# A change to a kernel

A Trainium2 kernel in Tile. Each change is traced through the code before it is run; then its result is given, and at the end why.

## The inputs

From the reference program:

~~~python
D_MODEL = 1024
BATCH = 1
SEQ = 256
DEPTH = 1
HEAD_DIM = 64
HEADS_DIFF = 4
HEADS_MOBA = 8
N_HEADS_TOTAL = HEADS_DIFF + HEADS_MOBA
DIFF_WIDTH = HEADS_DIFF * 2 * HEAD_DIM
MOBA_WIDTH = HEADS_MOBA * HEAD_DIM
MIX_WIDTH = DIFF_WIDTH + MOBA_WIDTH
IN_PROJ_WIDTH = 3 * MIX_WIDTH
DIFF_Q_BLOCK = 128
MOBA_BLOCK = 256
MOBA_TOPK = 3
MOBA_Q_CHUNK = 16
NUM_BUCKETS = 32
MAX_DISTANCE = 2048
N_GROUPS = 4
EXPERTS_PER_GROUP = 8
N_EXPERTS = N_GROUPS * EXPERTS_PER_GROUP
EXPERTS_PER_TOKEN = 2
EXPERT_HIDDEN = 256
DISPATCH_CHUNK = 256
RMS_EPS = 1e-6
NEG_INF = -1e30
kernel_name = 'hybrid_diffattn_moba_hier_moe'
_drawn_inputs = setup_inputs
def setup_inputs(seed: int = 0) -> dict:
    key = jax.random.key(seed)
    ks = jax.random.split(key, 20)
    f32 = jnp.float32
    def nrm(k, shape, scale):
        return jax.random.normal(k, shape, f32) * scale
    def gain(k, shape):
        return 1.0 + 0.05 * jax.random.normal(k, shape, f32)
    return {
        'x': nrm(ks[0], (BATCH, SEQ, D_MODEL), 1.0),
        'norm1_g': gain(ks[1], (DEPTH, D_MODEL)),
        'w_in': nrm(ks[2], (DEPTH, D_MODEL, IN_PROJ_WIDTH), D_MODEL ** -0.5),
        'diff_q_g': gain(ks[3], (DEPTH, HEAD_DIM)),
        'diff_k_g': gain(ks[4], (DEPTH, HEAD_DIM)),
        'lambda_q1': nrm(ks[5], (DEPTH, HEAD_DIM), 0.1),
        'lambda_k1': nrm(ks[6], (DEPTH, HEAD_DIM), 0.1),
        'lambda_q2': nrm(ks[7], (DEPTH, HEAD_DIM), 0.1),
        'lambda_k2': nrm(ks[8], (DEPTH, HEAD_DIM), 0.1),
        'diff_sub_g': gain(ks[9], (DEPTH, 2 * HEAD_DIM)),
        'moba_q_g': gain(ks[10], (DEPTH, HEAD_DIM)),
        'moba_k_g': gain(ks[11], (DEPTH, HEAD_DIM)),
        'rel_bias': nrm(ks[12], (NUM_BUCKETS, N_HEADS_TOTAL), 0.5),
        'w_out': nrm(ks[13], (DEPTH, MIX_WIDTH, D_MODEL), MIX_WIDTH ** -0.5),
        'norm2_g': gain(ks[14], (DEPTH, D_MODEL)),
        'router_group': nrm(ks[15], (DEPTH, D_MODEL, N_GROUPS), D_MODEL ** -0.5),
        'router_expert': nrm(ks[16], (DEPTH, N_GROUPS, D_MODEL, EXPERTS_PER_GROUP), D_MODEL ** -0.5),
        'w_gate': nrm(ks[17], (DEPTH, N_EXPERTS, D_MODEL, EXPERT_HIDDEN), D_MODEL ** -0.5),
        'w_up': nrm(ks[18], (DEPTH, N_EXPERTS, D_MODEL, EXPERT_HIDDEN), D_MODEL ** -0.5),
        'w_down': nrm(ks[19], (DEPTH, N_EXPERTS, EXPERT_HIDDEN, D_MODEL), EXPERT_HIDDEN ** -0.5),
    }
def setup_inputs(seed=0):
    import zlib
    import numpy as np
    out = dict(_drawn_inputs(seed))
    spreads = {}
    factors = {'lambda_q1': 8.0, 'moba_q_g': 3.675, 'moba_k_g': 3.434}
    for name, (base, spread) in spreads.items():
        noise = np.random.default_rng([zlib.crc32(name.encode()), seed]).standard_normal(out[name].shape)
        drawn = base * np.exp(spread * noise) if base else spread * noise
        out[name] = __import__('jax').numpy.asarray(drawn.astype(out[name].dtype))
    for name, factor in factors.items():
        out[name] = (out[name] * factor).astype(out[name].dtype)
    return out
~~~

## The kernel

This version passes the check below. Parts that the changes do not touch are left out, as marked.

~~~python
from contextlib import ExitStack
import numpy as np
import concourse.bass as bass
import concourse.tile as tile
from concourse import mybir
from concourse._compat import with_exitstack
F32 = mybir.dt.float32
F32R = mybir.dt.float32r
BF16 = mybir.dt.bfloat16
I32 = mybir.dt.int32
U32 = mybir.dt.uint32
AF = mybir.ActivationFunctionType
ALU = mybir.AluOpType
AX = mybir.AxisListType
PSUM = bass.MemoryType.PSUM
DRAM = bass.MemoryType.DRAM
P = 128
S = 256
D = 1024
NC = S // P
KC = D // P
HD = 64
E = 32
HID = 256
CAP = 32
EPS = 1e-6
LAMBDA_INIT = 0.8 - 0.6 * float(np.exp(-0.3 * 0))
RING = 16
SPLIT = 4
LATE, LATE2 = 4, 2
SLOTS = RING + LATE + LATE2
CUTS = (0,256,512,768,896,1024)
OVER_E = 28
ROWS_Q = 4
A_COLS = {}
_n = 0
for _name, _w in (("ident", P), ("g1", KC), ("gq", 2), ("gk", 2), ("sub", 1), ("g2", KC), ("g2p", KC),
                  ("iota", E), ("iota1", CAP), ("tri", P), ("router", KC * 40), ("lam", 4 * HD)):
    A_COLS[_name] = (_n, _n + _w)
    _n += _w
A_KEPT, A_LAM = A_COLS["tri"][0], A_COLS["lam"][0]
NB = 384
@with_exitstack
def hybrid_layer_kernel(ctx: ExitStack, tc: tile.TileContext, x, xt, w_in, w_out, w_gate, w_up, w_down, smalls, relb, out):
    nc = tc.nc
    ring = ctx.enter_context(tc.tile_pool(name="ring", bufs=RING))
    per = ctx.enter_context(tc.tile_pool(name="per", bufs=1))
    dram = ctx.enter_context(tc.tile_pool(name="dram", bufs=1, space=DRAM))
    sm = per.tile([P, A_KEPT], F32, name="sm")
    x2 = per.tile([P, NC, D], F32, name="x2")
    rstd = per.tile([P, NC], F32, name="rstd")
    neglam = per.tile([P, 1], F32, name="neglam")
    def col(name, i=None):
        a, b = A_COLS[name]
        return sm[:, a:b] if i is None else sm[:, a + i : a + i + 1]
    ident = col("ident")
    nc.scalar.preload_act_table_set("natural_log_exp_and_others")
    head = A_COLS["gq"][0]
    nc.sync.dma_start(sm[:, :head], smalls[:, :head])
    zeros = per.tile([P, P], BF16, name="zeros")
    nc.vector.memset(zeros, 0.0)
    def rows4(w, r0, c0):
        return w[r0 : r0 + 512, c0 : c0 + 512].rearrange("(k p) f -> p k f", p=P)
    units = []
    for c0 in (0, 512, 1024, 1536, 2048, 2560):
        for hf in range(2):
            units.append((rows4(w_in, hf * 512, c0), 4, 1))
    for grp in range(2):
        for nh in range(2):
            units.append((rows4(w_out, grp * 512, nh * 512), 4, 1))
    place = {e: [0, 0, 0] for e in range(E)}
    def expert_unit(e, i):
        src = (w_gate, w_up, w_down)[i][e]
        place[e][i] = len(units)
        if i < 2:
            units.append((src.rearrange("(p k) f -> p k f", p=P), KC, 1))
        else:
            units.append((src.rearrange("(k p) f -> p k f", p=P), 2, 1))
    for e in range(E):
        expert_unit(e, 0)
# ... lines 81 to 87 left out
    tiles = []
    early = {"units": 2}
    used = {"ring": [], "late": [], "late2": []}
    size = {"ring": RING, "late": LATE, "late2": LATE2}
    pools = {"ring": ring}
    LATE_AT = (30, 31, 32, 33)
    def home(j):
        if j >= 16 + SLOTS:
            return home(j - SLOTS)
        if j in LATE_AT:
            return "late"
        return "late2" if j >= 16 + RING + LATE else "ring"
    def fill(i, limit=len(units)):
        while len(tiles) < limit:
            j = len(tiles)
            h = home(j)
            if h not in pools:
                return
            cap = size[h] - (3 if h == "ring" and over_at - RING <= i < over_at else 0)
            if len(used[h]) >= cap and used[h][len(used[h]) - cap] >= i:
                return
            src, k, parts = units[j]
            t = pools[h].tile([P, 2048], F32, name=f"u{j}", tag=h)
            tv = t.rearrange("p (k f) -> p k f", k=k)
            for q in range(parts):
                if j == 0:
                    ks = slice(q * k // parts, (q + 1) * k // parts)
                    nc.sync.dma_start(tv[:, ks], src[:, ks])
                    xt_load(2, 4) if q == 0 else xt_load(4, 8)
                elif j < len(units) - 1:
                    nc.sync.dma_start(tv, src)
                else:
                    for a, b in zip(CUTS, CUTS[1:]):
                        nc.sync.dma_start(tv[:, :, a:b], src[:, :, a:b])
            tiles.append(t)
            used[h].append(j)
    def unit(i, low=None):
        fill(i if low is None else low, max(i + 1, early["units"]))
        return tiles[i]
    def rms_scale(ss, n, width, out_ap, pool):
        v = pool.tile([P, width], F32, name="rv", tag="rv", bufs=2)
        nc.vector.tensor_scalar(v, ss, 1.0 / n, EPS, op0=ALU.mult, op1=ALU.add)
        y0 = pool.tile([P, width], F32, name="ry", tag="ry", bufs=2)
        nc.scalar.activation(y0, v, AF.Ln)
        nc.scalar.activation(y0, y0, AF.Exp, scale=-0.5)
        t = pool.tile([P, width], F32, name="rt", tag="rt", bufs=2)
        nc.vector.tensor_tensor(t, y0, y0, op=ALU.mult)
        nc.vector.tensor_tensor(t, t, v, op=ALU.mult)
        nc.vector.tensor_scalar(t, t, -0.5, 1.5, op0=ALU.mult, op1=ALU.add)
        nc.vector.tensor_tensor(out_ap, y0, t, op=ALU.mult)
    def keep_warm(n, tag):
        if n:
            t = ps.tile([P, 512], F32, name="warm", tag=tag)
        for _ in range(n):
            nc.tensor.matmul(t, zeros, zeros.unsqueeze(1).broadcast_to([P, 4, P]), start=True, stop=True)
    mix = ExitStack()
    work = ExitStack()
    pm = work.enter_context(tc.tile_pool(name="pm", bufs=1, side="right"))
    ps = ctx.enter_context(tc.tile_pool(name="ps", bufs=2, space=PSUM))
    with ExitStack() as att:
        pq = att.enter_context(tc.tile_pool(name="pq", bufs=1))
        tiny = att.enter_context(tc.tile_pool(name="tiny", bufs=4))
        pa = att.enter_context(tc.tile_pool(name="pa", bufs=1))
        pw = att.enter_context(tc.tile_pool(name="pw", bufs=2))
        pd = att.enter_context(tc.tile_pool(name="pd", bufs=1))
        pb = att.enter_context(tc.tile_pool(name="pb", bufs=2))
        xhs = [p.tile([P, KC // 2, S], F32R, name="xh") for p in (pd, pm)]
        xls = [p.tile([P, KC // 2, S], F32R, name="xl") for p in (pd, pm)]
        qT = pq.tile([P, 4, S], F32, name="qT")
        kT = pq.tile([P, 4, S], F32, name="kT")
        rb = pb.tile([33, 12 + NB], F32, name="rb", tag="bias", bufs=3)
        rsb = pb.tile([12, NB], F32, name="rsb", tag="bias", bufs=3)
        rdr = dram.tile([12, NB], F32, name="rdr")
        gks = tiny.tile([P, 2], F32, name="gks", tag="gks", bufs=1)
        gsub = tiny.tile([P, 1], F32, name="gsub", tag="gsub", bufs=1)
        state = {}
        xts = [t.rearrange("p k t -> p (k t)") for t in (qT, kT)]
        def xt_load(a, b):
            half, j = divmod(a, KC // 2)
            nc.sync.dma_start(xts[half][:, j * S : (j + b - a) * S], xt[:, a * S : b * S])
        def x_split(k):
            half, j = divmod(k, KC // 2)
            src = xts[half][:, j * S : (j + 1) * S]
            h = xhs[half][:, j, :]
            nc.scalar.activation(h, src, AF.Copy, scale=col("g1", k))
            nc.vector.scalar_tensor_tensor(xls[half][:, j, :], src, col("g1", k), h.bitcast(F32),
                                           op0=ALU.mult, op1=ALU.subtract)
        def x_norm():
            for c in range(NC):
                sq = pa.tile([P, D], F32, name="sq", tag="vt")
                ss = tiny.tile([P, 1], F32, name="ss", tag="ss")
                nc.scalar.activation(sq, x2[:, c, :], AF.Square, accum_out=ss)
                rms_scale(ss, D, 1, rstd[:, c : c + 1], tiny)
        def scalars():
            lsc = tiny.tile([P, HD], F32, name="lsc", tag="lsc", bufs=1)
            ls = tiny.tile([P, 2], F32, name="ls", tag="ls", bufs=1)
            for i in range(2):
                a = i * 2 * HD
                nc.vector.tensor_tensor(lsc, lam[:, a : a + HD], lam[:, a + HD : a + 2 * HD], op=ALU.mult)
                nc.vector.tensor_reduce(ls[:, i : i + 1], lsc, axis=AX.X, op=ALU.add)
            nc.scalar.activation(ls, ls, AF.Exp)
            nc.vector.scalar_tensor_tensor(neglam, ls[:, 1:2], -LAMBDA_INIT, ls[:, 0:1], op0=ALU.add, op1=ALU.subtract)
            nc.vector.scalar_tensor_tensor(gks, col("gq"), HD**-0.5, col("gk"), op0=ALU.mult, op1=ALU.mult)
            nc.vector.tensor_scalar(gsub, col("sub"), 1.0 - LAMBDA_INIT, None, op0=ALU.mult)
        def bias_table():
            pb = ps.tile([P, 512], F32, name="pb", tag="tr")
            nc.tensor.matmul(pb[:12, :NB], rb[:, :12], rb[:, 12:], start=True, stop=True)
            nc.vector.tensor_copy(rsb, pb[:12, :NB])
            nc.sync.dma_start(rdr, rsb)
        def bias_loads():
            state["bias"] = [bias_tile(h0, nc.sync) for h0 in (0, 2, 4)]
        def bias_tile(h0, eng):
            t = pb.tile([P, 2, 256], F32, name="bias", tag="bias", bufs=3)
            src = bass.AP(tensor=rdr.tensor, offset=rdr.offset + h0 * NB, ap=[[1, P], [NB, 2], [1, 256]])
            eng.dma_start(t, src)
            return t
        def stage(u, k):
            raw = unit(u)[:, k * 512 : (k + 1) * 512]
            hi = pm.tile([P, 512], F32R, name="hi", tag="hi", bufs=SPLIT)
            lo = pm.tile([P, 512], F32R, name="lo", tag="lo", bufs=SPLIT)
            nc.scalar.activation(hi, raw, AF.Copy)
            (nc.gpsimd if u * 4 + k in (0,3,) else nc.vector).tensor_tensor(lo, raw, hi.bitcast(F32), op=ALU.subtract)
            return hi, lo
        def product_calls(hls, c, k0, first, last, pp, cols=slice(0, 512)):
            pp = pp[:, : cols.stop - cols.start]
            for kk, (hi, lo) in enumerate(hls):
                half, k = divmod(k0 + kk, KC // 2)
                ah = xhs[half][:, k, c * P : (c + 1) * P]
                al = xls[half][:, k, c * P : (c + 1) * P]
                for i, (a, w) in enumerate(((ah, hi), (al, hi), (ah, lo))):
                    yield lambda a=a, w=w, kk=kk, i=i: nc.tensor.matmul(
                        pp, a, w[:, cols], start=first and kk == 0 and i == 0, stop=last and kk == len(hls) - 1 and i == 2)
        def products(*args):
            for call in product_calls(*args):
                state["mm"] = call()
        def new_pp():
            return [ps.tile([P, 512], F32, name="pp", tag="pp") for _ in range(NC)]
        def post_qk(pps, g):
            ss = tiny.tile([P, NC, 8], F32, name="ssq", tag="ssq")
            raws = []
            for c in range(NC):
                raw = pb.tile([P, 8, HD], F32, name="qk", tag="qk", bufs=2)
# ... lines 230 to 234 left out
            for c in range(NC):
                sq = ps.tile([P, 512], F32, name="sq", tag="lg")
                nc.scalar.activation(sq, raws[c].rearrange("p h d -> p (h d)"), AF.Square)
                nc.vector.tensor_reduce(ss[:, c, :], sq.rearrange("p (h d) -> p h d", h=8), axis=AX.X, op=ALU.add)
            r = tiny.tile([P, NC, 8], F32, name="rq", tag="rq")
# ... lines 240 to 243 left out
        def heads_transposed(raws, dst, gscale):
            for c in range(NC):
                pt = ps.tile([P, 512], F32, name="pt", tag="tr")
                flat = raws[c].rearrange("p h d -> p (h d)")
                for j in range(4):
                    nc.tensor.transpose(pt[:, j * P : (j + 1) * P], flat[:, j * P : (j + 1) * P], ident)
                nc.scalar.activation(
                    dst[:, :, c * P : (c + 1) * P], pt.rearrange("p (j t) -> p j t", j=4), AF.Copy,
                    scale=1.0 if gscale is None else gscale)
        def post_v(pps):
            state["vt"] = dst = pa.tile([P, NC, 512], F32, name="vt", tag="vt")
            for c in range(NC):
                nc.scalar.activation(dst[:, c, :], pps[c], AF.Copy, scale=rstd[:, c : c + 1])
        def backward(ap):
            (ps_, pn), (_, n_) = ap.ap
            return bass.AP(tensor=ap.tensor, offset=ap.offset + n_ - 1, ap=[[ps_, pn], [-1, n_]])
        def step_a(g, hp):
            bt = state["bias"][hp // 2 if g == 0 else 2 + hp]
            lgs = [ps.tile([P, 512], F32, name="lg", tag="lg") for _ in range(2)]
            n = pw.tile([P, 2, 384], F32, name="n", tag="n", bufs=2)
# ... lines 264 to 270 left out
            for c in range(NC):
                nk = (c + 1) * P
                cs = slice(c * P, c * P + nk)
                mn = tiny.tile([P, 2], F32, name="mn", tag="mn")
                s = tiny.tile([P, 2], F32, name="s", tag="s")
# ... lines 276 to 281 left out
                rr = tiny.tile([P, 2], F32, name="rr", tag="rr")
# ... lines 283 to 286 left out
                else:
                    nc.vector.tensor_copy(state["rinv"][:, c, hp : hp + 1], rr[:, 0:1])
                    f = tiny.tile([P, 1], F32, name="f", tag="f")
                    nc.vector.scalar_tensor_tensor(f, s[:, 0:1], neglam, rr[:, 1:2], op0=ALU.mult, op1=ALU.mult)
                    nc.vector.scalar_tensor_tensor(n[:, 0, cs], n[:, 1, cs], f, n[:, 0, cs], op0=ALU.mult, op1=ALU.add)
        def step_b(g, hp):
            for m in range(1 if g == 0 else 2):
                pt = ps.tile([P, 512], F32, name="pt", tag="tr")
                for i in range(3):
                    nc.tensor.transpose(pt[:, i * P : (i + 1) * P], state[("n", g, hp)][:, m, i * P : (i + 1) * P], ident)
                w = pw.tile([P, 384], F32, name="wT", tag="wT", bufs=4)
                if m == 0:
                    nc.scalar.activation(w, pt[:, :384], AF.Copy)
                else:
                    nc.vector.tensor_copy(w, pt[:, :384])
                state[("wT", g, hp, m)] = w
        def step_c(g, hp):
# ... lines 304 to 310 left out
            at = ps.tile([P, 512], F32, name="at", tag="av")
# ... lines 312 to 321 left out
        def begin():
            state["av"] = [ps.tile([P, 512], F32, name="av", tag="av") for _ in range(NC)]
            state["rinv"] = tiny.tile([P, NC, 4], F32, name="rinv", tag="rinv")
        def finish():
            r = state["rinv"]
            r2 = tiny.tile([P, NC, 4], F32, name="r2", tag="r2")
            ss = tiny.tile([P, NC, 4], F32, name="ssa", tag="ssa")
            yt = pa.tile([P, NC, 512], F32, name="y", tag="vt")
# ... lines 330 to 336 left out
                nc.vector.tensor_reduce(ss[:, c, :], state["av"][c].rearrange("p (h d) -> p h d", h=4), axis=AX.X, op=ALU.add)
# ... lines 338 to 341 left out
        def transposed():
            for c in range(NC):
                flat = state["y"][c].rearrange("p h d -> p (h d)")
                pt = ps.tile([P, 512], F32, name="pt", tag="tr")
                for j in range(4):
                    nc.tensor.transpose(pt[:, j * P : (j + 1) * P], flat[:, j * P : (j + 1) * P], ident)
                pv = pt.rearrange("p (j t) -> p j t", j=4)
                h = xhs[0][:, :, c * P : (c + 1) * P]
                l = xls[0][:, :, c * P : (c + 1) * P]
                nc.scalar.activation(h, pv, AF.Copy, scale=gsub)
                nc.vector.scalar_tensor_tensor(l, pv, gsub, h.bitcast(F32), op0=ALU.mult, op1=ALU.subtract)
# ... lines 353 to 361 left out
        lam = pw.tile([P, 2, 384], F32, name="n", tag="n", bufs=2).rearrange("p m t -> p (m t)")[:, : 4 * HD]
        nc.sync.dma_start(lam, smalls[:, A_LAM : A_LAM + 4 * HD])
        def all_units():
            early["units"] = len(units)
        def attention(g, hp):
            return lambda: step_a(g, hp), lambda: step_b(g, hp), lambda: step_c(g, hp)
        (a0, b0, c0), (a1, b1, c1), (a2, b2, c2), (a3, b3, c3) = [attention(0, hp) for hp in range(4)]
        (d0, e0, f0), (d1, e1, f1), (d2, e2, f2), (d3, e3, f3) = [attention(1, hp) for hp in range(4)]
        def more_bias():
            state["bias"].append(bias_tile(2 * len(state["bias"]), nc.gpsimd))
# ... lines 372 to 379 left out
        def staged(i):
            for j in range(2 * i + SPLIT - 2, 2 * i + SPLIT):
                if j < 64:
                    ahead.append(stage(j // 4, j % 4))
            return [ahead.pop(0) for _ in range(2)]
# ... lines 385 to 410 left out
        for nh in range(2):
# ... lines 412 to 421 left out
    pools["late"] = ctx.enter_context(tc.tile_pool(name="late", bufs=LATE, reuse_waits="tile"))
    xq = ctx.enter_context(tc.tile_pool(name="xq", bufs=1, reuse_waits="tile"))
    x2q = xq.tile([P, NC, KC, P], F32, name="x2q")
    rt = ctx.enter_context(tc.tile_pool(name="rt", bufs=1, reuse_waits="tile"))
    ss2 = rt.tile([P, NC, 3], F32, name="ss2")
    xr = mix.enter_context(tc.tile_pool(name="xr", bufs=1, reuse_waits="tile"))
    tr = xr.tile([P, A_LAM - A_KEPT], F32, name="tr")
    nc.gpsimd.dma_start(tr, smalls[:, A_KEPT:A_LAM])
    tri = xr.tile([P, P], BF16, name="tri")
# ... lines 431 to 434 left out
    pls = [ps.tile([P, 512], F32, name="pl", tag="lg") for _ in range(NC)]
    sel = [{} for _ in range(NC)]
    def small(name, w, dt=F32, pool=None, tag=None, bufs=2):
        return (pool or rt).tile([P, w], dt, name=name, tag=tag or name, bufs=bufs)
    def added(c, n0, n, pp):
        for h in range(0, n, 256):
            dst = x2[:, c, n0 + h : n0 + h + 256]
            nc.vector.tensor_tensor(dst, dst, pp[:, h : h + 256], op=ALU.add)
            a = (n0 + h) // KC
            nc.gpsimd.tensor_copy(x2q[:, c, :, a : a + 256 // KC], dst.rearrange("t (p k) -> t k p", k=KC))
    def turned(c, n0, n, m):
        calls, xTs = [], []
        for h in range(n // m):
            pt = ps.tile([P, 512], F32, name="pt", tag="tr")[:, :m]
            src = x2[:, c, n0 + h * m : n0 + (h + 1) * m]
            dst = xr.tile([P, 2, P], F32, name="xT", tag="xT", bufs=3)
            def call(j, src=src, pt=pt, dst=dst, h=h):
                r = nc.tensor.transpose(pt[:, j * P : (j + 1) * P], src[:, j * P : (j + 1) * P], ident)
                if j == m // P - 1:
                    flat = dst.rearrange("p j t -> p (j t)")[:, :m]
                    if h == 1:
                        nc.vector.tensor_copy(flat, pt)
                    else:
                        nc.scalar.activation(flat, pt, AF.Copy)
                return r
# ... lines 460 to 463 left out
    def routed(c, n0, xTs):
        for j, (xT, i) in enumerate(xTs):
            k = n0 // P + j
            yield lambda k=k, xT=xT, i=i: nc.tensor.matmul(
                pls[c][:, :40], xT[:, i, :], rw[:, k, :], start=k == 0, stop=k == KC - 1)
    def squared(c, n0, n, pp, part):
        nc.scalar.activation(pp[:, :n], x2[:, c, n0 : n0 + n], AF.Square, accum_out=ss2[:, c, part : part + 1])
    def in_order(*calls):
        for call in calls:
            with tc.issue_after(state["mm"].ins):
                state["mm"] = call()
    def select(c):
        pl, d = pls[c], sel[c]
        gm, gi, pen = small("gm", 8), small("gi", 8, U32, xr), small("pen", 4, F32, xr)
        Lm, em, ei = small("Lm", E, F32, None, "t32", 3), small("em", 8), small("ei", 8, U32, xr)
        oh, mb = small("oh", 2 * E, BF16).rearrange("p (i e) -> p i e", i=2), small("mb", E, F32, None, "t32", 3)
        nc.vector.max(gm, pl[:, 32:40])
        nc.vector.max_index(gi, gm, pl[:, 32:40])
        nc.vector.tensor_tensor(pen, gi[:, 0:1].broadcast_to([P, 4]), col("iota")[:, 0:4], op=ALU.not_equal)
        nc.vector.scalar_tensor_tensor(
            Lm.rearrange("p (g e) -> p g e", g=4), pen.unsqueeze(2).broadcast_to([P, 4, 8]), -1.0e30,
            pl[:, 0:32].rearrange("p (g e) -> p g e", g=4), op0=ALU.mult, op1=ALU.add)
        nc.vector.max(em, Lm)
        nc.vector.max_index(ei, em, Lm)
        nc.vector.tensor_tensor(oh, ei[:, 0:2].unsqueeze(2).broadcast_to([P, 2, E]),
                                col("iota").unsqueeze(1).broadcast_to([P, 2, E]), op=ALU.is_equal)
        d["oh"] = oh
        prk = pl[:, 64 : 64 + E]
        in_order(*[lambda c2=c2, i=i: nc.tensor.matmul(
            prk, tri if c2 == c else ones, sel[c2]["oh"][:, i, :], start=c2 == 0 and i == 0, stop=c2 == c and i == 1)
            for c2 in range(c + 1) for i in range(2)])
        nc.vector.tensor_tensor(mb, oh[:, 0, :], oh[:, 1, :], op=ALU.add)
        nc.vector.scalar_tensor_tensor(R1[:, c, :], prk, 1.0, mb, op0=ALU.add, op1=ALU.mult)
        d.update(gm=gm, em=em)
    def token_scale(c):
        sst = small("sst", 1)
        nc.vector.tensor_tensor(sst, ss2[:, c, 0:1], ss2[:, c, 1:2], op=ALU.add)
        if c == 1:
            nc.vector.tensor_tensor(sst, sst, ss2[:, c, 2:3], op=ALU.add)
        rms_scale(sst, D, 1, rstd[:, c : c + 1], rt)
    def weights(c):
        r2, d = rstd[:, c : c + 1], sel[c]
        gm, em, oh = d["gm"], d["em"], d["oh"]
        ngm, gs, ge, ee, w1, w2 = (small(n, w, F32, ew) for n, w in (
            ("ngm", 2), ("gs", 1), ("ge", 4), ("ee", 1), ("w1", 1), ("w2", 1)))
        wa = small("wa", E, F32, None, "t32", 3)
        nc.vector.scalar_tensor_tensor(ngm[:, 0:1], gm[:, 0:1], -1.0, r2, op0=ALU.mult, op1=ALU.mult)
        nc.vector.scalar_tensor_tensor(ngm[:, 1:2], em[:, 0:1], -1.0, r2, op0=ALU.mult, op1=ALU.mult)
        nc.scalar.activation(ge, pls[c][:, 32:36], AF.Exp, bias=ngm[:, 0:1], scale=r2, accum_out=gs)
        nc.scalar.activation(ee, em[:, 1:2], AF.Exp, bias=ngm[:, 1:2], scale=r2)
        nc.vector.tensor_scalar(w1, ee, 1.0, gs, op0=ALU.add, op1=ALU.mult)
        nc.vector.reciprocal(w1, w1)
        nc.vector.tensor_tensor(w2, w1, ee, op=ALU.mult)
        nc.vector.tensor_scalar(wa, oh[:, 1, :], w2, None, op0=ALU.mult)
        nc.vector.scalar_tensor_tensor(W[:, c, :], oh[:, 0, :], w1, wa, op0=ALU.mult, op1=ALU.add)
    u = 16
    G = 4
    x2p = x2.rearrange("t c (p k) -> t c k p", k=KC)
    g2p = A_COLS["g2p"][0]
    def places(g, c):
        p = ew.tile([P, G, CAP], F32, name="Pm", tag="Pm", bufs=2)
        r = R1[:, c, g * G : (g + 1) * G].unsqueeze(2).broadcast_to([P, G, CAP])
        it = col("iota1").unsqueeze(1).broadcast_to([P, G, CAP])
        nc.vector.tensor_tensor(p, r, it, op=ALU.is_equal)
        ps_ = ew.tile([P, G * CAP], F32, name="Ps", tag="Ps", bufs=2)
        state["ps"] = nc.vector.tensor_scalar(ps_, p.rearrange("p g s -> p (g s)"), rstd[:, c : c + 1], None, op0=ALU.mult)
        return p, ps_
    def gathered(st, q4, pg, a, b):
        state["xe"] = nc.vector.tensor_tensor(
            st["xe"][:, q4 * 4 : q4 * 4 + 4, a:b], pg.rearrange("p (j t) -> p j t", j=4)[:, :, a:b],
            sm[:, g2p + q4 * 4 : g2p + q4 * 4 + 4].unsqueeze(2).broadcast_to([P, 4, b - a]), op=ALU.mult)
    def prep(g):
        st = {"g": g}
        st["P"] = [places(g, c) for c in range(NC)]
        st["xe"] = ew.tile([P, KC, G * CAP], F32, name="xe", tag="xe", bufs=1)
        for q4 in range(2):
            pg = ps.tile([P, 512], F32, name="pg", tag="tr")
            for j in range(4):
                for c in range(NC):
                    pe(nc.tensor.matmul(pg[:, j * P : (j + 1) * P], x2q[:, c, q4 * 4 + j, :], st["P"][c][1],
                                        start=c == 0, stop=c == NC - 1))
            gathered(st, q4, pg, 0, P)
        return st
    def weighted(st):
        g = st["g"]
        pt = ps.tile([P, 512], F32, name="ptr", tag="tr")
        for c in range(NC):
            q = st["P"][c][1].rearrange("p (g s) -> p g s", g=G)
            nc.vector.tensor_tensor(q, st["P"][c][0],
                                    W[:, c, g * G : (g + 1) * G].unsqueeze(2).broadcast_to([P, G, CAP]), op=ALU.mult)
            pe(nc.tensor.transpose(pt[:, c * P : (c + 1) * P], q.rearrange("p g s -> p (g s)"), ident))
        if g < E // G - 1:
            st["pT"] = ex.tile([P, S], F32, name="pT", tag="pT")
            st["o"] = ex.tile([P, D], F32, name="oG", tag="oG")
        else:
            t = pools["late"].tile([P, 2048], F32, name="oL", tag="late")
            st["o"], st["pT"] = t[:, :D], t[:, D : D + S]
        nc.scalar.activation(st["pT"], pt[:, :S], AF.Copy)
    def pe(call):
        state["mm"] = tc.keep_in_program_order(call)
    def half(e, st, i, low):
        j0 = (e % G) * CAP
        t = unit(place[e][i], low)
        wv = t.rearrange("p (k f) -> p k f", k=KC)
        pg = ps.tile([P, 512], F32, name="pgu", tag="pp")
        for r in range(KC // ROWS_Q):
            for q in range(ROWS_Q):
                k = q * (KC // ROWS_Q) + r
                pe(nc.tensor.matmul(pg[q * CAP : (q + 1) * CAP, :HID], st["xe"][:, k, j0 : j0 + CAP], wv[:, k, :],
                                    start=r == 0, stop=r == KC // ROWS_Q - 1, tile_position=(0, q * CAP)))
        return t, pg
    def gate(e, st):
        t, pg = half(e, st, 0, place[e - 1][0] if e else None)
        st["parts"] = t
        nc.scalar.activation(t[:, :HID], pg[:, :HID], AF.Copy)
        return t
    def up(e, st, t):
        _, pg = half(e, st, 1, place[e][0])
        nc.vector.tensor_copy(t[:, HID : 2 * HID], pg[:, :HID])
    def folded(t):
        pt = ps.tile([P, 512], F32, name="ptr", tag="tr")
        for j in range(4):
            pe(nc.tensor.transpose(pt[:, j * P : (j + 1) * P], t[:, j * P : (j + 1) * P], ident))
        parts = pt.rearrange("p (j q s) -> p j s q", j=4, q=ROWS_Q)
        gu = ew.tile([P, 4, CAP], F32, name="gu", tag="gu", bufs=1)
        nc.vector.tensor_reduce(gu[:, :2], parts[:, :2], axis=AX.X, op=ALU.add)
        nc.scalar.activation(gu[:, :2], gu[:, :2], AF.Silu)
        nc.vector.tensor_reduce(gu[:, 2:], parts[:, 2:], axis=AX.X, op=ALU.add)
        hT = ew.tile([P, 2, CAP], F32, name="hT", tag="hT", bufs=2)
        nc.vector.tensor_tensor(hT, gu[:, :2], gu[:, 2:], op=ALU.mult)
        return hT
    def warmed(n, tag):
        t = ps.tile([P, 512], F32, name="warm", tag=tag)
        for _ in range(n):
            pe(nc.tensor.matmul(t, zeros, zeros.unsqueeze(1).broadcast_to([P, 4, P]), start=True, stop=True))
    def down(e, st, hT, low):
        j0 = (e % G) * CAP
        dv = unit(place[e][2], low).rearrange("p (c n) -> p c n", c=2)
        pd = ps.tile([P, 512], F32, name="pd", tag="tr")
        for c in range(2):
            for j in range(4):
                pe(nc.tensor.matmul(pd[j * 32 : (j + 1) * 32, :256], hT[:, c, :], dv[:, c, j * 256 : (j + 1) * 256],
                                    start=c == 0, stop=c == 1, tile_position=(0, j * 32)))
        for j in range(4):
            dst = st["o"][j0 : j0 + CAP, j * 256 : (j + 1) * 256]
            if j % 2 == 0:
                nc.scalar.activation(dst, pd[j * 32 : (j + 1) * 32, :256], AF.Copy)
            else:
                nc.vector.tensor_copy(dst, pd[j * 32 : (j + 1) * 32, :256])
    y = []
    def combined(st, c, nh):
        pe(nc.tensor.matmul(y[c][nh], st["pT"][:, c * P : (c + 1) * P], st["o"][:, nh * 512 : (nh + 1) * 512],
                            start=st["g"] == 0, stop=st["g"] == E // G - 2))
        if st["g"] == E // G - 2:
            dst = x2[:, c, nh * 512 : (nh + 1) * 512]
            nc.vector.tensor_tensor(dst, dst, y[c][nh], op=ALU.add)
    def combine(st):
        if not y:
            y.extend([ps.tile([P, 512], F32, name="y", tag=t) for t in ("lg", "av")] for _ in range(NC))
        for c in range(NC):
            for nh in range(2):
                combined(st, c, nh)
    def last(e, st, hT):
        j0 = (e % G) * CAP
        dv = unit(place[e][2]).rearrange("p (c n) -> p c n", c=2)
        def first(j):
            pd = ps.tile([P, 512], F32, name="pd", tag="pp")
            a, b = CUTS[j], CUTS[j + 1]
            for c in range(2):
                pe(nc.tensor.matmul(pd[j0 : j0 + CAP, : b - a], hT[:, c, :], dv[:, c, a:b],
                                    start=c == 0, stop=c == 1, tile_position=(0, j0)))
            nc.scalar.activation(st["o"][j0 : j0 + CAP, a:b], pd[j0 : j0 + CAP, : b - a], AF.Copy)
        first(0)
        for j in range(len(CUTS) - 1):
            if j < len(CUTS) - 2:
                first(j + 1)
            cs = slice(CUTS[j], CUTS[j + 1])
            w = CUTS[j + 1] - CUTS[j]
            for c in range(NC):
                py = ps.tile([P, 512], F32, name="py", tag="lg" if c == 0 else "av")
                pe(nc.tensor.matmul(py[:, :w], st["pT"][:, c * P : (c + 1) * P], st["o"][:, cs], start=True, stop=True))
                nc.vector.tensor_tensor(x2[:, c, cs], x2[:, c, cs], py[:, :w], op=ALU.add)
            nc.sync.dma_start(out[:, cs].rearrange("(c p) n -> p c n", p=P), x2[:, :, cs])
    def overflow():
        rv = nc.values_load(flag[0:1, 0:1], min_val=0, max_val=S)
        used["ring"] += [over_at - 1] * 3
        with tc.If(rv > CAP):
            tA = ring.tile([P, 2048], F32, name="tA", tag="ring")
            tW = ring.tile([P, 2048], F32, name="tW", tag="ring")
            tH = ring.tile([P, 2048], F32, name="tH", tag="ring")
            xT = tA.rearrange("p (k t) -> p k t", k=KC)
            xn = tW.rearrange("p (c k t) -> p c k t", c=NC, k=KC)
            for c in range(NC):
                nc.scalar.activation(xn[:, c], x2p[:, c], AF.Copy, scale=rstd[:, c : c + 1])
                for q4 in range(2):
                    pt = ps.tile([P, 512], F32, name="ptr", tag="tr")
                    for j in range(4):
                        nc.tensor.transpose(pt[:, j * P : (j + 1) * P], xn[:, c, q4 * 4 + j, :], ident)
                    nc.vector.tensor_tensor(
                        xT[:, q4 * 4 : q4 * 4 + 4, c * P : (c + 1) * P], pt.rearrange("p (j t) -> p j t", j=4),
                        sm[:, g2p + q4 * 4 : g2p + q4 * 4 + 4].unsqueeze(2).broadcast_to([P, 4, P]), op=ALU.mult)
            hv = tH[:, 0:512].rearrange("p (c t) -> p c t", c=2)
            sv = tH[:, 512:1024].rearrange("p (c t) -> p c t", c=2)
            wo = tH[:, 1024 : 1024 + NC * E].rearrange("p (c e) -> p c e", c=NC)
            wc = tH[:, 1152 : 1152 + NC]
            for c in range(NC):
                nc.vector.scalar_tensor_tensor(wo[:, c, :], R1[:, c, :], CAP + 0.5, W[:, c, :], op0=ALU.is_gt, op1=ALU.mult)
            with tc.For_i(0, E, 1) as ie:
                for i, wsrc in enumerate((w_gate, w_up)):
                    nc.sync.dma_start(tW.rearrange("p (k f) -> p k f", k=KC),
                                      wsrc[bass.ds(ie, 1)].rearrange("a (p k) f -> p (a k) f", p=P))
                    wv = tW.rearrange("p (k f) -> p k f", k=KC)
                    for c in range(2):
                        ph = ps.tile([P, 512], F32, name="ph", tag="pp")
                        for k in range(KC):
                            nc.tensor.matmul(ph[:, :S], wv[:, k, c * P : (c + 1) * P], xT[:, k, :], start=k == 0, stop=k == KC - 1)
                        if i == 0:
                            nc.scalar.activation(sv[:, c, :], ph[:, :S], AF.Silu)
                        else:
                            nc.vector.tensor_tensor(hv[:, c, :], sv[:, c, :], ph[:, :S], op=ALU.mult)
                nc.sync.dma_start(tW.rearrange("p (c n) -> p c n", c=2),
                                  w_down[bass.ds(ie, 1)].rearrange("a (c p) n -> p (a c) n", p=P))
                wv = tW.rearrange("p (c n) -> p c n", c=2)
                for c in range(NC):
                    nc.vector.tensor_copy(wc[:, c : c + 1], wo[:, c, bass.ds(ie, 1)])
                    for nh in range(2):
                        py = ps.tile([P, 512], F32, name="py", tag="tr")
                        for kc in range(2):
                            nc.tensor.matmul(py, hv[:, kc, c * P : (c + 1) * P], wv[:, kc, nh * 512 : (nh + 1) * 512],
                                             start=kc == 0, stop=kc == 1)
                        dst = x2[:, c, nh * 512 : (nh + 1) * 512]
                        nc.vector.scalar_tensor_tensor(dst, py, wc[:, c : c + 1], dst, op0=ALU.mult, op1=ALU.add)
    st = {"g": 0, "P": []}
    for nh, c in ((0, 1), (0, 0), (1, 0)):
        if (nh, c) != (0, 0):
            hls = [h for b in range(2) for h in staged(28 + nh * 2 + b)]
        pp = ps.tile([P, 512], F32, name="pp", tag="pp")
# ... lines 701 to 709 left out
    ppa, ppb, *pgs = [ps.tile([P, 512], F32, name="pp", tag=t) for t in ("pp", "av", "av", "pp")]
# ... lines 711 to 719 left out
    ew = ctx.enter_context(tc.tile_pool(name="ew", bufs=2, side="right", reuse_waits="tile"))
    ones = ew.tile([P, P], BF16, name="ones", bufs=1)
    nc.gpsimd.memset(ones, 1.0)
    W = ew.tile([P, NC, E], F32, name="W", bufs=1)
    R1 = ew.tile([P, NC, E], F32, name="R1", bufs=1)
    flag = ew.tile([P, 1], I32, name="flag", bufs=1)
    pools["late2"] = ctx.enter_context(tc.tile_pool(name="late2", bufs=LATE2, side="right", reuse_waits="tile"))
# ... lines 727 to 735 left out
    for c in range(NC):
# ... lines 737 to 740 left out
        if c == 1:
            mix.close()
            ex = ctx.enter_context(tc.tile_pool(name="ex", bufs=1, reuse_waits="tile"))
            st["xe"] = ew.tile([P, KC, G * CAP], F32, name="xe", tag="xe", bufs=1)
        calls = [lambda k=k, c=c: nc.tensor.matmul(
            pgs[k // 4][:, k % 4 * P : k % 4 * P + P], x2q[:, c, k, :], st["P"][c][1],
            start=False, stop=c == 1 and k % 4 == 3) for k in range(KC)]
        if c == 0:
            in_order(*calls[:4])
            held = calls[4:]
        else:
            in_order(*held, *calls)
    for a, b in ((0, CAP), (CAP, G * CAP)):
        for q4 in range(2):
            gathered(st, q4, pgs[q4], a, b)
    t = gate(0, st)
    up(0, st, t)
    with tc.issue_after(state["ps"].ins):
        for c in range(NC):
            weights(c)
    pc = pls[1][:, 128 : 128 + E]
    for c in range(NC):
        for i in range(2):
            pe(nc.tensor.matmul(pc, ones, sel[c]["oh"][:, i, :], start=c == 0 and i == 0, stop=c == NC - 1 and i == 1))
    cm = small("cm", 1)
    with tc.issue_after(state["ps"].ins):
        nc.vector.tensor_reduce(cm, pc, axis=AX.X, op=ALU.max)
        nc.vector.tensor_copy(flag, cm)
    before, queue = None, []
    for e in range(1, E):
        g, i = divmod(e, G)
# ... lines 772 to 774 left out
        t = gate(e, st)
        queue.append((e - 1, old, folded(old_t)))
        if i == 2 and g > 0:
            combine(before)
        up(e, st, t)
        if i == G - 1 and g < E // G - 1:
            nxt = prep(g + 1)
        if i == 2:
            weighted(st)
        if e == E - 1:
            warmed(2, "lg")
        if e > 1:
            down(*queue.pop(0), place[e][0])
        if e == OVER_E:
            overflow()
    hT = folded(t)
    down(*queue.pop(0), place[E - 1][0])
    warmed(2, "lg")
    last(E - 1, st, hT)
_OUTS = [((1, 256, 1024), "float32")]
def _bucket_onehot():
    i = np.arange(NB)
    dist = i - 127
    n = np.maximum(dist, 0)
    nf = np.maximum(n, 1).astype(np.float64)
    large = 16 + (np.log(nf / 16) / np.log(2048 / 16) * 16 + 1e-9).astype(np.int64)
    b = np.where(n < 16, n, np.minimum(large, 31))
    oh = np.zeros((33, NB), np.float32)
    oh[b, i] = 1.0
    oh[:, dist < 0] = 0.0
    oh[32, dist < 0] = 1.0
    return oh
def _layout(inputs):
    a = {k: np.asarray(v) for k, v in inputs.items()}
    def pk(v):
        return v.reshape(KC, P).T
    def two(v):
        return np.concatenate([v, v])
    def rows(v):
        return np.broadcast_to(v[None, :], (P, v.shape[0]))
    idx = np.arange(P)
    parts = {
        "ident": np.eye(P, dtype=np.float32),
        "g1": pk(a["norm1_g"][0]),
        "gq": np.stack([two(a["diff_q_g"][0]), two(a["moba_q_g"][0])], 1),
        "gk": np.stack([two(a["diff_k_g"][0]), two(a["moba_k_g"][0])], 1),
        "sub": a["diff_sub_g"][0][:, None],
        "lam": rows(np.concatenate([a["lambda_q1"][0], a["lambda_k1"][0], a["lambda_q2"][0], a["lambda_k2"][0]])),
        "g2": pk(a["norm2_g"][0]),
        "g2p": a["norm2_g"][0].reshape(P, KC),
        "tri": (idx[:, None] < idx[None, :]).astype(np.float32),
        "iota": rows(np.arange(E, dtype=np.float32)),
        "iota1": rows(np.arange(1, CAP + 1, dtype=np.float32)),
        "router": np.concatenate(
            [a["router_expert"][0].transpose(1, 0, 2).reshape(D, E), a["router_group"][0], a["router_group"][0]], 1
        ).reshape(KC, P, 40).transpose(1, 0, 2).reshape(P, KC * 40),
    }
    smalls = np.concatenate([parts[n] for n in A_COLS], 1).astype(np.float32, copy=False)
    relb = np.concatenate(
        [np.concatenate([a["rel_bias"], np.full((1, 12), -1e30, np.float32)], 0), _bucket_onehot()], 1)
    return {
        "x": a["x"][0], "xt": a["x"][0].reshape(S, KC, P).transpose(2, 1, 0).reshape(P, KC * S), "w_in": a["w_in"][0], "w_out": a["w_out"][0], "w_gate": a["w_gate"][0],
        "w_up": a["w_up"][0], "w_down": a["w_down"][0], "smalls": smalls, "relb": relb,
    }
def kernel(**inputs):
    import concourse.bacc as _bacc
    from concourse.bass_utils import run_bass_kernel_spmd as _run
    nc = _bacc.Bacc("TRN2", target_bir_lowering=False, num_devices=1)
    arrays, args = {}, []
    for name, a in _layout(inputs).items():
        a = np.ascontiguousarray(a)
        arrays[f"in_{name}_dram"] = a
        args.append(nc.dram_tensor(f"in_{name}_dram", a.shape, mybir.dt.from_np(a.dtype), kind="ExternalInput").ap())
    outs = []
    for i, (shape, dtype) in enumerate(_OUTS):
        outs.append(nc.dram_tensor(f"out_{i}_dram", shape, mybir.dt.from_np(np.dtype(dtype)), kind="ExternalOutput").ap())
# ... lines 851 to 855 left out
~~~

## The check

Each version is built for the chip and then run in the instruction-level simulator with its race detector on. The run must end, and the outputs must be finite and agree with the reference within bounds. A version can fail by a data race, a semaphore race, a deadlock, NaN or inf, wrong values, a read of memory that it has not written, or a refusal by the build. The simulator fills memory that was never written with NaN and refuses most reads of bytes that still belong to an earlier tile. Tile gives a tile its slot at its first write; tiles of one tag take their slots in the order in which the code first writes them, while other ready work may be reordered; a deadlock over slots is found when the kernel is built. The race detector takes semaphore waits and drains, with what follows from them, as order. Queue order serves between TensorE's matmuls and transposes, except in the row-tile case below; on another engine it does not order a compute instruction's write after an earlier compute instruction's read, whatever the distance. It also counts as data races, when nothing orders them, two engines on one PSUM bank and 32-partition quadrant, reads included; two matmuls from different row tiles of one tiling mode into one bank and quadrant; and two Pool instructions in which different Q7 cores both read or both write the same 16 partitions, the cores being counted from each operand's start partition. A wait on an engine's compute instruction covers its earlier compute instructions. Most reads of SBUF or PSUM bytes last written under another tensor's name are refused, padding included.

## Change 1, to the kernel above

~~~diff
--- before.py
+++ after.py
@@ -29,7 +29,7 @@
 SPLIT = 4
 LATE, LATE2 = 4, 2
 SLOTS = RING + LATE + LATE2
-CUTS = (0,256,512,768,896,1024)
+CUTS = ((0, 0, 1024), (1, 0, 512), (1, 512, 1024))
 OVER_E = 28
 ROWS_Q = 4
 A_COLS = {}
@@ -117,8 +117,8 @@
                 elif j < len(units) - 1:
                     nc.sync.dma_start(tv, src)
                 else:
-                    for a, b in zip(CUTS, CUTS[1:]):
-                        nc.sync.dma_start(tv[:, :, a:b], src[:, :, a:b])
+                    for c, a, b in CUTS:
+                        nc.sync.dma_start(tv[:, c, a:b], src[:, c, a:b])
             tiles.append(t)
             used[h].append(j)
     def unit(i, low=None):
@@ -518,6 +518,7 @@
         nc.vector.scalar_tensor_tensor(W[:, c, :], oh[:, 0, :], w1, wa, op0=ALU.mult, op1=ALU.add)
     u = 16
     G = 4
+    CROSS = [(j, c) for c in range(NC) for j in range(4)]
     x2p = x2.rearrange("t c (p k) -> t c k p", k=KC)
     g2p = A_COLS["g2p"][0]
     def places(g, c):
@@ -544,20 +545,30 @@
                                         start=c == 0, stop=c == NC - 1))
             gathered(st, q4, pg, 0, P)
         return st
+    def weighted_last(st):
+        t = pools["late"].tile([P, 2048], F32, name="oL", tag="late")
+        st["o"], st["pT"] = t[:, :D].rearrange("p (i n) -> p i n", i=G), t[:, D:].rearrange("p (i t) -> p i t", i=G)
+        for i in range(G):
+            pt = ps.tile([P, 512], F32, name="ptr", tag="tr")
+            for c in range(NC):
+                q = st["P"][c][1].rearrange("p (j s) -> p j s", j=G)
+                e = st["g"] * G + i
+                nc.vector.tensor_scalar(q, st["P"][c][0][:, i : i + 1, :].broadcast_to([P, G, CAP]),
+                                        W[:, c, e : e + 1], None, op0=ALU.mult)
+                pe(nc.tensor.transpose(pt[:, c * P : (c + 1) * P], q.rearrange("p j s -> p (j s)"), ident))
+            nc.scalar.activation(st["pT"][:, i, :], pt[:, :S], AF.Copy)
     def weighted(st):
         g = st["g"]
+        if g == E // G - 1:
+            return weighted_last(st)
         pt = ps.tile([P, 512], F32, name="ptr", tag="tr")
         for c in range(NC):
             q = st["P"][c][1].rearrange("p (g s) -> p g s", g=G)
             nc.vector.tensor_tensor(q, st["P"][c][0],
                                     W[:, c, g * G : (g + 1) * G].unsqueeze(2).broadcast_to([P, G, CAP]), op=ALU.mult)
             pe(nc.tensor.transpose(pt[:, c * P : (c + 1) * P], q.rearrange("p g s -> p (g s)"), ident))
-        if g < E // G - 1:
-            st["pT"] = ex.tile([P, S], F32, name="pT", tag="pT")
-            st["o"] = ex.tile([P, D], F32, name="oG", tag="oG")
-        else:
-            t = pools["late"].tile([P, 2048], F32, name="oL", tag="late")
-            st["o"], st["pT"] = t[:, :D], t[:, D : D + S]
+        st["pT"] = ex.tile([P, S], F32, name="pT", tag="pT")
+        st["o"] = ex.tile([P, D], F32, name="oG", tag="oG")
         nc.scalar.activation(st["pT"], pt[:, :S], AF.Copy)
     def pe(call):
         state["mm"] = tc.keep_in_program_order(call)
@@ -596,54 +607,63 @@
         t = ps.tile([P, 512], F32, name="warm", tag=tag)
         for _ in range(n):
             pe(nc.tensor.matmul(t, zeros, zeros.unsqueeze(1).broadcast_to([P, 4, P]), start=True, stop=True))
+    def down_product(hT, dv, pd, cs, js):
+        for c in cs:
+            for j in js:
+                pe(nc.tensor.matmul(pd[j * 32 : (j + 1) * 32, :256], hT[:, c, :], dv[:, c, j * 256 : (j + 1) * 256],
+                                    start=c == 0, stop=c == 1, tile_position=(0, j * 32)))
     def down(e, st, hT, low):
-        j0 = (e % G) * CAP
+        i = e % G
         dv = unit(place[e][2], low).rearrange("p (c n) -> p c n", c=2)
         pd = ps.tile([P, 512], F32, name="pd", tag="tr")
-        for c in range(2):
-            for j in range(4):
-                pe(nc.tensor.matmul(pd[j * 32 : (j + 1) * 32, :256], hT[:, c, :], dv[:, c, j * 256 : (j + 1) * 256],
-                                    start=c == 0, stop=c == 1, tile_position=(0, j * 32)))
+        down_product(hT, dv, pd, range(2), range(4))
+        if st["g"] == E // G - 1:
+            moved(st, i, pd, slice(0, P))
+            return
         for j in range(4):
-            dst = st["o"][j0 : j0 + CAP, j * 256 : (j + 1) * 256]
+            dst = st["o"][i * CAP : (i + 1) * CAP, j * 256 : (j + 1) * 256]
             if j % 2 == 0:
                 nc.scalar.activation(dst, pd[j * 32 : (j + 1) * 32, :256], AF.Copy)
             else:
                 nc.vector.tensor_copy(dst, pd[j * 32 : (j + 1) * 32, :256])
+    def moved(st, i, pd, rows):
+        nc.scalar.activation(st["o"][rows, i, :P], pd[rows, :P], AF.Copy)
+        nc.vector.tensor_copy(st["o"][rows, i, P:], pd[rows, P:256])
+    def spread(st, i, pairs):
+        for j, c in pairs:
+            r = slice(j * CAP, (j + 1) * CAP)
+            pe(nc.tensor.matmul(y[j][:, c * 256 : c * 256 + 256], st["pT"][r, i, c * P : (c + 1) * P],
+                                st["o"][r, i, :], start=False, stop=i == G - 1 and c == NC - 1, tile_position=(j * CAP, 0)))
     y = []
-    def combined(st, c, nh):
-        pe(nc.tensor.matmul(y[c][nh], st["pT"][:, c * P : (c + 1) * P], st["o"][:, nh * 512 : (nh + 1) * 512],
-                            start=st["g"] == 0, stop=st["g"] == E // G - 2))
-        if st["g"] == E // G - 2:
-            dst = x2[:, c, nh * 512 : (nh + 1) * 512]
-            nc.vector.tensor_tensor(dst, dst, y[c][nh], op=ALU.add)
     def combine(st):
         if not y:
-            y.extend([ps.tile([P, 512], F32, name="y", tag=t) for t in ("lg", "av")] for _ in range(NC))
+            y.extend(ps.tile([P, 512], F32, name="y", tag=t) for t in ("lg", "lg", "av", "av"))
         for c in range(NC):
-            for nh in range(2):
-                combined(st, c, nh)
+            for j in range(4):
+                pe(nc.tensor.matmul(y[j][:, c * 256 : c * 256 + 256], st["pT"][:, c * P : (c + 1) * P],
+                                    st["o"][:, j * 256 : (j + 1) * 256], start=st["g"] == 0 and c == 0, stop=False))
+    def residual(c):
+        for j in range(4):
+            pe(nc.tensor.matmul(y[j][:, c * 256 : c * 256 + 256], ident, x2[:, c, j * 256 : (j + 1) * 256],
+                                start=False, stop=False))
     def last(e, st, hT):
-        j0 = (e % G) * CAP
         dv = unit(place[e][2]).rearrange("p (c n) -> p c n", c=2)
-        def first(j):
-            pd = ps.tile([P, 512], F32, name="pd", tag="pp")
-            a, b = CUTS[j], CUTS[j + 1]
-            for c in range(2):
-                pe(nc.tensor.matmul(pd[j0 : j0 + CAP, : b - a], hT[:, c, :], dv[:, c, a:b],
-                                    start=c == 0, stop=c == 1, tile_position=(0, j0)))
-            nc.scalar.activation(st["o"][j0 : j0 + CAP, a:b], pd[j0 : j0 + CAP, : b - a], AF.Copy)
-        first(0)
-        for j in range(len(CUTS) - 1):
-            if j < len(CUTS) - 2:
-                first(j + 1)
-            cs = slice(CUTS[j], CUTS[j + 1])
-            w = CUTS[j + 1] - CUTS[j]
-            for c in range(NC):
-                py = ps.tile([P, 512], F32, name="py", tag="lg" if c == 0 else "av")
-                pe(nc.tensor.matmul(py[:, :w], st["pT"][:, c * P : (c + 1) * P], st["o"][:, cs], start=True, stop=True))
-                nc.vector.tensor_tensor(x2[:, c, cs], x2[:, c, cs], py[:, :w], op=ALU.add)
-            nc.sync.dma_start(out[:, cs].rearrange("(c p) n -> p c n", p=P), x2[:, :, cs])
+        pd = ps.tile([P, 512], F32, name="pd", tag="tr")
+        down_product(hT, dv, pd, (0,), range(4))
+        warmed(2, "pp")
+        for nh in range(2):
+            down_product(hT, dv, pd, (1,), (2 * nh, 2 * nh + 1))
+            moved(st, G - 1, pd, slice(nh * 64, nh * 64 + 64))
+            j0 = 2 * nh
+            spread(st, G - 1, [(j, c) for c in range(NC) for j in (j0, j0 + 1)])
+            for c, eng in enumerate((nc.scalar, nc.sync)):
+                for j in (j0, j0 + 1):
+                    dst = x2[:, c, j * 256 : (j + 1) * 256]
+                    if j == j0:
+                        nc.scalar.activation(dst, y[j][:, c * 256 : c * 256 + 256], AF.Copy)
+                    else:
+                        nc.vector.tensor_copy(dst, y[j][:, c * 256 : c * 256 + 256])
+                eng.dma_start(out[c * P : (c + 1) * P, nh * 512 : nh * 512 + 512], x2[:, c, nh * 512 : nh * 512 + 512])
     def overflow():
         rv = nc.values_load(flag[0:1, 0:1], min_val=0, max_val=S)
         used["ring"] += [over_at - 1] * 3
@@ -782,14 +802,18 @@
         if i == 2:
             weighted(st)
         if e == E - 1:
-            warmed(2, "lg")
+            hT = folded(t)
         if e > 1:
             down(*queue.pop(0), place[e][0])
         if e == OVER_E:
             overflow()
-    hT = folded(t)
+        if e == E - 2:
+            residual(0)
+    residual(1)
+    spread(st, 0, CROSS)
+    spread(st, 1, CROSS)
     down(*queue.pop(0), place[E - 1][0])
-    warmed(2, "lg")
+    spread(st, 2, CROSS)
     last(E - 1, st, hT)
 _OUTS = [((1, 256, 1024), "float32")]
 def _bucket_onehot():
~~~

### Trace

1. The diff, hunk by hunk.
 - `CUTS` becomes (c, a, b) triples, and the last unit's DMAs follow them.
 - `CROSS` lists (j, c), j = 0..3, c = 0..1.
 - `weighted_last` splits tile `oL` (tag "late") into `o` [128, 4, 256] and `pT` [128, 4, 256], using `Ps`, `Pm`, `W` and tag "tr".
 - `weighted` keeps only the `ex` branch.
 - `down_product`, `moved` and `spread` are new; `down` branches for group 7.
 - `combine` gets four y banks, "lg", "lg", "av", "av". `residual` adds x2 through `ident`.
 - `last` is rewritten, with tag "tr", `warmed(2, "pp")`, and output DMAs on scalar and sync.
 - The loop tail moves `folded(31)` ahead of `down(29)`, drops both "lg" warm-ups, and adds residuals and spreads.

2. Last unit's load. With k = 2 the tile view is [128, 2, 1024]. The triples give c=0 0..1024, c=1 0..512 and c=1 512..1024. Together these cover all 2048 columns once, and source and destination slices have equal shapes. No byte of `dv` stays unwritten.

3. `weighted_last`. `t[:, :D]` is 1024 = 4×256, and `t[:, D:]` is another 1024, so the tile is exactly filled. It stays in the same tag and size as the old `oL`. For i = 0, e = 28: `q` is [128, 4, 32], and the input is `P[c][0][:, 0:1, :]` broadcast over four, with the [P,1] scalar `W[:, c, 28]`. The transpose puts row j*32+s equal to the weight of slot s, the same for every j. i = 3 uses e = 31. Each `pt[:, :256]` is written for c = 0 and 1 before the scalar copy. `q` is rewritten for the next i after a PE read; Tile tracks that tile dependency. `Ps` was last needed by the gathers in `prep(7)`, at e = 27. Both halves of the arithmetic hold.

4. Does `o` exist and is it full when read? At iteration e the queue pops e-2: e = 2 pops 0, e = 30 pops 28, e = 31 pops 29, and the tail pops 30. `weighted(st)` for group 7 runs at e = 30 before `down(28)`. `moved` writes columns 0..127 by scalar and 128..255 by vector, all 128 rows. `spread` 0 follows down(28), 1 follows down(29), 2 follows down(30), and 3 is inside `last` after each half's `moved`. Lines 772 to 774, which bind `old`, are left out; the printed queue order agrees with this.

5. PSUM bits in y. For g = 0, c = 0, `start` is true: each bank j has its bits cleared and columns 0..255 written. For c = 1, `start` is false, the bits of columns 256..511 are clear, so that write overwrites. Groups 1 to 6 add. The Trainium skill's PSUM page gives exactly this rule: clear per bank and quadrant, then overwrite where the bit is clear. `residual` and `spread` use start=False and add. No other start reaches those banks. `stop` is only on c = 1, and the same page says last_mm has no effect.

6. Slots of y. Tag "lg" has two bufs and held `pls`; "av" has two. The first writes run j = 0..3 in code order: lg, lg, av, av. `pls` is last read by the weights and the flag reduction before the loop, and the av tiles by `gathered`. After e = 6 the y tiles hold both slots of both tags until the end. Does any later tile ask for "lg" or "av"? `warmed(2, "lg")` is gone twice, `py` in `last` is gone, and overflow uses "tr" and "pp". None remains.

7. Row tiles. `spread` uses tile positions (0,0), (32,0), (64,0), (96,0), K = 32, M = 128. Row tile j writes bank y[j] only, so two row tiles of this mode never meet in a bank, for any i or c. `down_product` uses column tiles with K = 128, into `pd`. `residual(1)` writes y[j] with the full array just before `spread` adds there: these differ in tiling mode, and the full tile includes each row strip, so the conflict rule for row tiles of one mode does not name them. `residual(1)` writes columns 256..511, and the first spread trip writes 0..255. The accumulation order between the full-array write and the strip still rests on queue order across a mode change; some doubt stays. Operand starts 0/32/64/96 match the tile positions.

8. Two engines in one bank. In `moved` scalar reads `pd[rows, :128]` while vector reads `pd[rows, 128:256]`, the same bank and quadrant. The check counts that as a race unless ordered. These are one Tile tensor, and the framework serializes any same-bank pair of different engines within a tensor. In `last`, y[j0] goes to scalar and y[j0+1] to vector, different banks. The second `down_product` half writes quadrants 2 and 3 of `pd` while rows 0..63 are read; the same serialization or the quadrant split closes it.

9. hT slots. Tag "hT" has bufs=2. At e = 31 the queue holds hT29 and hT30, then `hT = folded(t)` makes a third before `down(29)` frees hT29. Does this lock? hT31's write waits for the matmuls of down(29). Those need hT29, expert 29's down weights, and a "tr" slot. "tr" order is ptr30, ptr31, pd29: pd29 needs ptr30's slot, which folded(30)'s reductions free. PE order puts only the transposes of folded(31) before down(29), and these read `t`, not hT31. pd30 needs ptr31, freed by the two reductions into `gu`, which precede the hT31 multiply. `gu` has one buffer and frees after hT30's write, which needs hT28, freed by down(28) at e = 30. No edge returns to hT31: the vector multiply just waits while other ready vector work is placed. No cycle.

10. Residual and overflow. `overflow` at e = 28 updates x2 inside the If; `residual(0)` runs at e = 30 after `combine` of group 6, `residual(1)` after the loop. Both read final x2. x2 is no longer increased by vector at group 6, so nothing is counted twice. The identity product in F32 keeps x2 within ordinary fp32 accuracy.

11. `last` indexing. down c=0 starts four quadrants, c=1 adds for j 0,1, then 2,3; the starts are per quadrant, so they do not clear each other. y[j][:, c*256:] goes to x2[:, c, j*256:], and then out rows c*128 and columns nh*512 on 512-wide pieces. The four DMAs cover the output once; copies precede each DMA by tile tracking, and the residual's PE reads precede the overwriting. `warmed(2, "pp")` takes a slot whose pgu reader is done earlier.

12. Weighing. No certain fault was found. The riskiest accesses are the third live hT tile, closed by down(29) not depending on it, and the row-tiled adds of different strips, closed by each strip j keeping to bank y[j]. The forecast is a pass, with residual doubt over slot scheduling and the mode change.

Verdict before the run: it passes the check (chance of passing: 77 in 100).

### Result

The version passed the check. It also gave the right result on a Trainium2 chip.

## Why change 1 passed

A near version failed with a data race:

~~~text
PsumBankConflict: PSUM bank conflict (core 0): PE WRITE(y_2049) and the earlier PE WRITE(y_2049) both use PSUM bank 7, partitions 0-31, and nothing orders them: the earlier instruction is PE instruction #1674 and engine PE is only synchronized with PE instructions through #1659. PSUM collision: two Tensor Engine matmuls from different row tiles (stationary operands at SBUF partitions 0 and 32, tiling mode 32x128) write the same PSUM bank quadrant (partitions 0-127 and 0-127) without ordering. The PE array runs different row tiles of one tiling mode concurrently; on trn2 this is NRT error 1004 (PSUM_COLLISION) at 4 or more fp32 columns per matmul and silently wrong sums at 1-2 columns.
[cut]
~~~

From that version to this one (the hunks that bear on the fault; one other is left out):

~~~diff
--- before.py
+++ after.py
@@ -519,5 +519,5 @@
     u = 16
     G = 4
-    CROSS = ((0, 0), (2, 0), (1, 1), (3, 1), (1, 0), (3, 0), (0, 1), (2, 1))
+    CROSS = [(j, c) for c in range(NC) for j in range(4)]
     x2p = x2.rearrange("t c (p k) -> t c k p", k=KC)
     g2p = A_COLS["g2p"][0]
@@ -633,19 +633,18 @@
         for j, c in pairs:
             r = slice(j * CAP, (j + 1) * CAP)
-            pe(nc.tensor.matmul(y[c][j // 2][:, j % 2 * 256 : j % 2 * 256 + 256], st["pT"][r, i, c * P : (c + 1) * P],
-                                st["o"][r, i, :], start=False, stop=i == G - 1, tile_position=(j * CAP, 0)))
+            pe(nc.tensor.matmul(y[j][:, c * 256 : c * 256 + 256], st["pT"][r, i, c * P : (c + 1) * P],
+                                st["o"][r, i, :], start=False, stop=i == G - 1 and c == NC - 1, tile_position=(j * CAP, 0)))
     y = []
-    def combined(st, c, nh):
-        pe(nc.tensor.matmul(y[c][nh], st["pT"][:, c * P : (c + 1) * P], st["o"][:, nh * 512 : (nh + 1) * 512],
-                            start=st["g"] == 0, stop=False))
     def combine(st):
         if not y:
-            y.extend([ps.tile([P, 512], F32, name="y", tag=t) for t in ("lg", "av")] for _ in range(NC))
+            y.extend(ps.tile([P, 512], F32, name="y", tag=t) for t in ("lg", "lg", "av", "av"))
         for c in range(NC):
-            for nh in range(2):
-                combined(st, c, nh)
+            for j in range(4):
+                pe(nc.tensor.matmul(y[j][:, c * 256 : c * 256 + 256], st["pT"][:, c * P : (c + 1) * P],
+                                    st["o"][:, j * 256 : (j + 1) * 256], start=st["g"] == 0 and c == 0, stop=False))
     def residual(c):
-        for nh in range(2):
-            pe(nc.tensor.matmul(y[c][nh], ident, x2[:, c, nh * 512 : (nh + 1) * 512], start=False, stop=False))
+        for j in range(4):
+            pe(nc.tensor.matmul(y[j][:, c * 256 : c * 256 + 256], ident, x2[:, c, j * 256 : (j + 1) * 256],
+                                start=False, stop=False))
     def last(e, st, hT):
         dv = unit(place[e][2]).rearrange("p (c n) -> p c n", c=2)
~~~

The place most likely to break was `spread`. It issues products over four 32-row strips, one quarter of the output columns each, with `tile_position=(j * CAP, 0)`, so matmuls from different row tiles can be in flight together.

The line that keeps it right is `y[j][:, c * 256 : c * 256 + 256]`: strip j always writes the bank of `y[j]`, and only `c` selects the column half. Four y tiles from `("lg", "lg", "av", "av")` are four live PSUM tiles, so no two strips share a bank.

The near version wrote `y[c][j // 2]`, which puts strips 0 and 1 (and 2 and 3) in one tile, in different column halves. Its message names two PE writes to `y_2049`, bank 7, from row tiles at partitions 0 and 32, mode 32x128. That fits `j` = 0 and 1 with one `c`; which call made the pair is not known, since the message names none. Its old `CROSS` kept such pairs four matmuls apart, which orders nothing.

The rule comes from the message, and the Trainium skill's PSUM page agrees: different row tiles may not access one bank at once, and software must order them. `combine` and `residual` follow the same layout. With `start` only at `c == 0` of group 0, the `c == 1` half finds clear bits and overwrites.

The trace in hindsight. The forecast was right. Step 7 decided it: "Row tile j writes bank y[j] only".

Step 6 is false where it says "the av tiles by `gathered`". `ppa, ppb, *pgs` takes tags "pp", "av", "av", "pp", so `gathered` reads one av tile, `pgs[0]`; the other av tile is `ppb`, and `pgs[1]` is "pp". The reader of `ppb` is in left-out lines.

Step 4 rested on the left-out binding of `old`.

The pass settles the doubts of steps 7 and 12: the move from full-array writes to strips, and the third `hT` behind two buffers, gave no fault in the build or the simulator, and the chip result was right.

To carry over. When matmuls in different row tiles of one tiling mode accumulate in PSUM, list the bank and quadrants each row tile writes for every index, and check that no two row tiles share a bank and quadrant without a wait or an explicit drain; disjoint columns or distance in the queue do not order them.
